# A change to a kernel

A Trainium2 kernel in raw Bass. Each change is traced through the code before it is run; then its result is given, and at the end why.

## The inputs

From the reference program:

~~~python
D_MODEL = 1024
BATCH = 1
SEQ = 512
DEPTH = 1
CTX_LEN = 256
GRID_W = 64
HEAD_DIM = 64
BRANCH_WIDTH = 512
N_BRANCH = 3
A_HEADS = 8
A_KV_HEADS = 2
WINDOW = 128
B_HEADS = 8
B_KV_HEADS = 2
C_HEADS = 4
C_DK = 128
C_DV = 128
CHUNK = 64
BLOCK = 128
D_FF = 2816
CONV_W = 3
ROPE_THETA = 10000.0
AXIS_ROPE_DIM = HEAD_DIM // 2
N_MOD = 6
EPS = 1e-6
NEG_BIG = -1e30
PROJ_SIZES = (A_HEADS * HEAD_DIM, A_KV_HEADS * HEAD_DIM, A_KV_HEADS * HEAD_DIM,
              B_HEADS * HEAD_DIM, B_KV_HEADS * HEAD_DIM, B_KV_HEADS * HEAD_DIM,
              C_HEADS * C_DK, C_HEADS * C_DK, C_HEADS * C_DK, C_HEADS * C_DV, C_HEADS * C_DV,
              N_BRANCH * D_MODEL)
PROJ_WIDTH = sum(PROJ_SIZES)
DEPTH_2 = 2
N_MEM = 256
ROPE_THETA_2 = 500000.0
Q_BLOCK = 128
MLA_HEADS = 8
MLA_NOPE = 64
MLA_ROPE = 32
MLA_V = 64
MLA_Q_LORA = 384
MLA_KV_LORA = 256
SGU_GROUPS = 4
SGU_GROUP_DIM = 64
SGU_WIDTH = SGU_GROUPS * SGU_GROUP_DIM
SGU_CHUNK = 128
DIFF_HEADS = 4
DIFF_QK_DIM = 32
def setup_inputs(seed=0):
    out = dict(first_inputs(seed))
    for name, value in second_inputs(seed + 1).items():
        if name != "x":
            out[name + "_2"] = value
    return out
def setup_inputs(seed=0):
    import zlib
    import numpy as np
    out = dict(_drawn_inputs(seed))
    spreads = {}
    factors = {'norm_mix': 4.802,
     'sink_a': 8.0,
     'qn_b': 8.0,
     'kn_b': 8.0,
     'gn_c': 6.491,
     'b_dw': 4.158,
     'mla_cq_g_2': 8.0,
     'mla_ckv_g_2': 4.38,
     'diff_lam_k1_2': 4.438,
     'diff_lam_k2_2': 3.819,
     'ffn_conv_b_2': 5.833,
     'sgu_norm_g_2': 3.589,
     'sgu_b_s_2': 3.56,
     'diff_sub_g_2': 2.933}
    for name, (base, spread) in spreads.items():
        noise = np.random.default_rng([zlib.crc32(name.encode()), seed]).standard_normal(out[name].shape)
        drawn = base * np.exp(spread * noise) if base else spread * noise
        out[name] = jnp.asarray(drawn.astype(out[name].dtype))
    for name, factor in factors.items():
        out[name] = (out[name] * factor).astype(out[name].dtype)
    return out
~~~

## The kernel

This version passes the check below. Parts that the changes do not touch are left out, as marked.

~~~python
from contextlib import ExitStack
import numpy as np
import concourse.bass as bass
from concourse import mybir
F32 = mybir.dt.float32
F32R = mybir.dt.float32r
I32 = mybir.dt.int32
ALU = mybir.AluOpType
ACT = mybir.ActivationFunctionType
AX = mybir.AxisListType
P = 128
D = 1024
KT = D // P
T = 512
TB = T // P
CT = 256
CB = CT // P
ALLT = CT + T
FF = 2816
FT = FF // P
HD = 64
# ... lines 22 to 32 left out
SLAB = 16
RING = 4
# ... lines 35 to 44 left out
APART = (MOD_TILES - MOD_FIRST) * KT // SLAB + BY_DVE_SLABS
# ... lines 46 to 48 left out
for _name, _n in (("mod", MOD_TILES * KT), ("C", 16 * KT), ("A", QKV_BLOCKS), ("B", QKV_BLOCKS),
                  ("cg", 4 * KT), ("merge", KT * 3 * (KT + 4)), ("out", KT * KT), ("up", 2 * FT * KT),
                  ("down", KT * FT)):
    B1_AT[_name] = _at
    _at += _n
B1_SLABS = _at // SLAB
for _name in B1_AT:
    if _name != "mod":
        B1_AT[_name] -= APART * SLAB
WHOLE_SLABS = B1_AT["C"] // SLAB
assert WHOLE_SLABS * SLAB == B1_AT["C"]
assert _at == B1_SLABS * SLAB
RING_SLABS = B1_SLABS - APART
FRONT = B1_AT["A"] // SLAB
assert B1_AT["A"] % SLAB == 0 and B1_AT["merge"] == (FRONT + 8) * SLAB
MERGE = B1_AT["merge"] // SLAB
GATE_BLOCKS = lambda g: 12 * g
BRANCH_BLOCKS = lambda g: 12 * g + 8
MERGE_PIECES = (
    ((0, GATE_BLOCKS(0), 8), (8, GATE_BLOCKS(1), 4), (12, GATE_BLOCKS(1) + 4, 4)),
    ((0, GATE_BLOCKS(2), 8), (8, GATE_BLOCKS(3), 8)),
    ((0, GATE_BLOCKS(4), 8), (8, GATE_BLOCKS(5), 4), (12, GATE_BLOCKS(5) + 4, 4)),
    ((0, BRANCH_BLOCKS(1), 4), (4, BRANCH_BLOCKS(4), 4), (8, BRANCH_BLOCKS(2), 4), (12, BRANCH_BLOCKS(5), 4)),
# ... lines 72 to 84 stand in the diff
B2_AT["mk"], B2_AT["mv"] = B2_AT["mq"], B2_AT["mq"] + KT * KT
AT_QUERY = B2_AT["mq"] + 6 * SLAB
AT_VALUE = B2_AT["mq"] + 7 * SLAB
assert B2_AT["mk"] % SLAB == 0
for _at in (B1_AT["up"], B2_AT["up"]):
    assert _at % SLAB == 0 and 2 * KT == SLAB
SLABS = B1_SLABS + LAYERS * B2_SLABS
def columns(fields):
    at, places = 0, {}
# ... lines 94 to 110 left out
def build_program(nc, stream, xT_in, ctxT_in, memT_in, pos_in, const_in, axial_in, par1_in, par2_in, out):
    stack = ExitStack()
    with stack:
# ... lines 114 to 117 left out
        def new(scope, name, shape, dt):
            tensor = scope.enter_context(nc.sbuf_tensor(own_name(name), shape, dt))
            place[name] = nc.sbuf_base - int(np.prod(shape[1:])) * 4
            return tensor
        def sb(name, shape, dt=F32):
            return new(stack, name, shape, dt)
        def same_place(name, of, shape, dt, at=0):
            return nc.alloc_sbuf_tensor_at(own_name(name), shape, dt, offset=place[of] + at)
        first_consts, last_consts = slice(0, CONST["levels"]), slice(CONST["freq"], CONST_W)
# ... lines 127 to 135 left out
        def to_grid(scope, name):
            rest = -((nc.sbuf_base + 31) // 32 * 32) % (4 * T)
            if rest:
                scope.enter_context(nc.sbuf_tensor(name, [P, rest // 4], F32))
        to_grid(stack, "grid")
        ring = sb("ring", [P, RING, SLAB, P])
        ring_lo = same_place("ring_lo", "ring", [P, RING, SLAB, P], F32R)
# ... lines 143 to 149 left out
        bank = stack.enter_context(nc.psum_tensor("bank", [P, 8, 512], F32))
# ... lines 151 to 160 left out
        class Signal:
            def __init__(self, role, count, shares=None):
                role = shares or role
                if role not in roles:
                    roles[role] = stack.enter_context(nc.semaphore(role))
                self.sem, self.start = roles[role], used_here.get(role, 0)
                used_here[role] = self.start + count
            def at(self, n):
                return n + self.start
# ... lines 170 to 175 stand in the diff
        class Stream:
            base, fed, begun, pending, rounded, halved = 0, 0, 0, False, 0, 0
            def count(self, slab, turn=0):
                return self.base + slab + 1 + turn
            def loads(self, slab, turn=0):
                return ((self.base + slab) // RING + 1 + turn) * 16
            def begin(self, pe, block, whole):
                slab = block // SLAB
                if slab >= self.begun:
                    assert slab == self.begun
                    if whole:
                        pe.wait_ge(slab_loaded[(self.base + slab) % RING], self.loads(slab))
# ... lines 188 to 191 left out
            def slab(self, slab):
                return ring[:, (self.base + slab) % RING, :, :].rearrange("p b n -> p (b n)")
            def slab_hi(self, slab):
                return ring_hi[:, (self.base + slab) % HI, :, :].rearrange("p b n -> p (b n)")
            def round(self, act, slab, loop=None, j=0, free=False):
                g = self.base + slab + j
                turns, slabs = (0, j) if loop is None else (loop, loop * RING + j)
                act.wait_ge(slab_loaded[g % RING], self.loads(slab + j, turns))
                if loop is None and g == FRONT + 3:
# ... lines 201 to 206 stand in the diff
            def halve(self, dve, slab, loop=None, j=0):
                slabs = j if loop is None else loop * RING + j
                dve.wait_ge(slab_rounded, self.count(slab, slabs) - WHOLE_SLABS)
                lower = ring_lo[:, (self.base + slab + j) % RING, :, :].rearrange("p b n -> p (b n)")
                nc.vector.tensor_tensor(lower, self.slab(slab + j), self.slab_hi(slab + j).bitcast(F32), ALU.subtract)\
                    .then_inc(slab_split, 1)
            def round_to(self, act, slab, last):
                while self.rounded <= min(slab, last - 1):
# ... lines 215 to 220 left out
            def first_two(self, pe, slab):
                assert slab == self.begun and not self.pending
# ... lines 223 to 228 left out
            def parts(self, b, n=1):
                slab, at = divmod(b, SLAB)
                assert at + n <= SLAB
                return (ring_hi[:, (self.base + slab) % HI, at:at + n, :].rearrange("p b n -> p (b n)"),
                        ring_lo[:, (self.base + slab) % RING, at:at + n, :].rearrange("p b n -> p (b n)"))
            def mm_whole(self, pe, b, out, lhsT, start, stop):
                self.begin(pe, b, True)
                slab, at = divmod(b, SLAB)
                w = ring[:, (self.base + slab) % RING, at:at + 4, :].rearrange("p b n -> p (b n)")
# ... lines 238 to 242 left out
            def mm(self, pe, b, n, out, operand, still, start, stop):
# ... lines 244 to 246 left out
                for w, x in ((w_hi, x_hi), (w_hi, x_lo), (w_lo, x_hi)):
                    lhsT, rhs = (w, x) if still else (x, w)
                    ins = nc.tensor.matmul(out, lhsT, rhs, start=start and w is w_hi and x is x_hi, stop=stop and w is w_lo)
# ... lines 250 to 253 left out
            def feed(self, sp, last):
                upto_slab = min(last, self.begun + RING - 1)
                while self.fed < upto_slab:
                    s = self.fed
                    g = self.base + s
                    if g >= RING:
                        sp.wait_ge(slab_begun, g - RING + 2)
                    dst = ring[:, g % RING, :, :].rearrange("p b n -> p (b n)")
                    if g - FRONT in (2, 3):
                        halves = stream[FRONT + APART + 2:FRONT + APART + 6:3]
                        if g - FRONT == 2:
                            src = halves[:, :, 0:KT * P].rearrange("s p n -> p s n")
                            dst = dst.rearrange("p (s n) -> p s n", s=2)
                        else:
                            src = halves[1][:, KT * P:2 * KT * P].rearrange("p (k n) -> p k n", n=P)
                            dst = ring[:, g % RING, 1::2, :]
                            sp.dma_start(ring[:, g % RING, 0::2, :], halves[0][:, KT * P:2 * KT * P].rearrange("p (k n) -> p k n", n=P))\
                                .then_inc(half_slab_loaded, 16)
                    elif 0 <= g - FRONT < 8:
                        src = stream[g + APART + (3 if g - FRONT < 2 else 2 if g - FRONT < 6 else -6)]
                    elif 0 <= g - MERGE < len(MERGE_PIECES):
                        *others, (to, of, n) = MERGE_PIECES[g - MERGE]
                        for o_to, o_of, o_n in others:
                            o_slab, o_at = divmod(o_of, SLAB)
                            sp.dma_start(dst[:, o_to * P:(o_to + o_n) * P], stream[MERGE + APART + o_slab][:, o_at * P:(o_at + o_n) * P])\
                                .then_inc(pieces_loaded[g - MERGE], 16)
                        dst = dst[:, to * P:(to + n) * P]
                        src = stream[MERGE + APART + of // SLAB][:, of % SLAB * P:(of % SLAB + n) * P]
                    elif g < RING_SLABS:
                        src = stream[g if g < WHOLE_SLABS else g + APART]
                    else:
                        place = g + APART
                        n = (g - RING_SLABS) % B2_SLABS - MQ_FIRST
                        if 0 <= n < 6:
                            place += MQ_SLABS
                        elif n == 6:
                            place -= 6
                        elif n in (7, 8):
                            place += MQ_SLABS - 1
# ... lines 293 to 298 stand in the diff
        ws.limit, ws.rounded, ws.halved = RING_SLABS, WHOLE_SLABS, WHOLE_SLABS
        def stage(name, tensor=None, scalar=None, vector=None, gpsimd=None, sync=None):
            with nc.Block() as block:
                if tensor:
                    @block.tensor
                    def _(pe):
                        tensor(pe)
                @block.sync
# ... lines 307 to 327 left out
        class Split:
            def __init__(self, hi, lo, whole=None):
                self.whole, self.hi, self.lo, self.ready, self.waited, self.base, self.by_turns = whole, hi, lo, None, 0, 0, None
            def part(self, pe, k, cols=slice(None)):
                if self.ready is not None and k >= self.waited:
# ... lines 333 to 343 left out
        def linear(name, tiles, banks=8, sync=None, operands=(), last_split=None, norm=None, also=None, pool_also=None, pe_also=None, outs=None, busy=0, by_two=False, lead=None):
            n_act = sum(t[0] == "act" for t in tiles)
            limit = ws.limit if last_split is None else last_split
# ... lines 347 to 358 left out
            four = lead is not None or norm is not None and norm.before and norm.jobs[0]["tiles"] == KT
            def four_tiles(pe):
# ... lines 361 to 364 left out
                def part_of(n, k):
                    products = tiles[n][2]
                    slab, at = divmod(products["at"] + k, SLAB)
# ... lines 368 to 389 left out
            def tensor(pe):
# ... lines 391 to 399 left out
                while n < len(tiles):
# ... lines 401 to 416 left out
                    for k in range(kts):
                        b = products["at"] + k * width
                        for out_ap, operand in zip(outs, products["tokens"]):
                            last = ws.mm(pe, b, width, out_ap, operand(pe, k), products["still"], k == 0, k == kts - 1)
# ... lines 421 to 428 left out
                return tiles[0][2]["at"] // SLAB
# ... lines 430 to 488 left out
        def weights_still(at, kts, x, cols=slice(None), first=0):
            return dict(at=at, kts=kts, width=1, still=True, tokens=[lambda pe, k: x.part(pe, first + k, cols)])
        def weights_moving(at, kts, n, tokens):
            return dict(at=at, kts=kts, width=n, still=False, tokens=tokens)
        def act_copy(dst, func=ACT.Copy, scale=1.0):
            return lambda act, ps: nc.scalar.activation(dst, ps, func, scale=scale)
        def dve_copy(dst):
            return lambda dve, ps: nc.vector.tensor_copy(dst, ps)
        def logs_with_exps(act):
            nc.scalar.preload_act_table_set("natural_log_exp_and_others")
        def root_of_mean(act, dst, sums):
            nc.scalar.activation(dst, sums, ACT.Ln, bias=con("eps", 1), scale=1.0 / D)
            act.drain()
            return nc.scalar.activation(dst, dst, ACT.Exp, scale=-0.5)
        class Norms:
            def __init__(self, jobs, squares, scales, sync=None, loaded=None, splits=None, given=False):
                self.given = 1 if given else 0
                self.jobs, self.squares, self.scales, self.sync = jobs, squares, scales, sync
                self.loaded, self.before = loaded, splits is not None
                self.sum_banks = (6, 7) if self.before else (0, 1)
                self.starts = [sum(j["tiles"] for j in jobs[:n]) for n in range(len(jobs))]
                total = sum(j["tiles"] for j in jobs)
                self.unsquared = jobs[0]["tiles"] if given else 0
                split = sum(j["tiles"] for j in jobs if j["end"] and j["end"][0] == "split")
# ... lines 513 to 517 left out
                self.halved = (jobs[0]["tiles"] + 1) // 2 if splits and jobs[0]["tiles"] == KT and not jobs[0]["end"][3] else 0
# ... lines 519 to 532 left out
            def square(self, act, n, tiles):
# ... lines 534 to 536 left out
                for k in tiles:
                    place_of, used = self.square_at(n, k)
                    if used is not None:
                        act.wait_ge(self.square_summed.sem, self.square_summed.at(used))
                    nc.scalar.activation(place_of, j["src"](k), ACT.Square).then_inc(self.square_ready.sem, 1)
# ... lines 542 to 544 left out
                    self.square(act, 0, range(jobs[0]["tiles"]))
# ... lines 546 to 548 left out
                    more = jobs[n + 1]["tiles"] if n + 1 < len(jobs) else 0
# ... lines 550 to 555 left out
                        act.wait_ge(self.square_summed.sem, self.square_summed.at(starts[n] + j["tiles"] - self.unsquared))
# ... lines 557 to 564 left out
                        for k in range(j["tiles"]):
# ... lines 566 to 582 left out
                    for k in range(j["tiles"]):
# ... lines 584 to 586 left out
                                         start=k == 0, stop=k == j["tiles"] - 1).then_inc(self.square_summed.sem, 1)
            def vector(self, dve):
                uppers = 0
                for n, j in enumerate(self.jobs):
# ... lines 591 to 598 left out
                    for k in range(j["tiles"] + (LAG if split else 0)):
# ... lines 600 to 603 left out
                        if k < j["tiles"]:
                            dst = j["src"](k) if j["end"] and j["end"][0] == "times" else j["out"](k)
                            nc.vector.scalar_tensor_tensor(dst, j["src"](k), j["gain"](k), self.scales[:, n % 2, 0:j["cols"]],
# ... lines 607 to 620 left out
            def gpsimd(self, pool):
# ... lines 622 to 626 left out
                for n, j in enumerate(self.jobs):
                    if j["end"] and j["end"][0] == "times":
                        for k in range(j["tiles"]):
                            pool.wait_ge(self.normed.sem, self.normed.at(self.starts[n] + k + 1))
                            nc.gpsimd.tensor_tensor(j["out"](k), j["end"][1](k), j["src"](k), ALU.mult)
# ... lines 632 to 635 left out
        class PostNorm:
            def __init__(self, gain, raw, squares, scales, by_pool=True, to=None, left=0):
                if not by_pool:
                    self.pool_tiles = ()
                self.to, self.stored = to, Signal("stored", 16 * KT if to is not None else 0)
# ... lines 641 to 681 left out
            def next_sums(self, pe):
                if self.to is not None:
# ... lines 684 to 695 left out
            def next_rms(self, act):
                if self.to is not None:
# ... lines 698 to 706 left out
            def store(self, sp):
                for n in range(KT):
                    self.wait_added(sp, n)
                    sp.dma_start(self.to[:, n, :], xT[:, n, :]).then_inc(self.stored.sem, 16)
                sp.wait_ge(self.stored.sem, self.stored.at(16 * KT))
            def next_squares(self, act):
                if self.to is not None:
# ... lines 714 to 723 left out
            def vector(self, dve, second):
                dve.wait_ge(self.scale_ready.sem, self.scale_ready.at(1))
                for n in range(KT + 1):
                    if n < KT:
                        src = bank[:, n, :] if n else self.raw[:, 0, :]
                        nc.vector.scalar_tensor_tensor(self.raw[:, n, :], src, self.gain(n), self.scale, ALU.mult, ALU.mult)\
# ... lines 730 to 765 left out
        def memory_attention(name, q, k, v, x, out, work):
# ... lines 767 to 788 left out
            def tensor(pe):
# ... lines 790 to 800 left out
                def value_block(b, tb):
                    if b == 0 and tb == 0:
                        pe.wait_ge(tile_read.sem, tile_read.at(2))
                    c = slice(tb * P, (tb + 1) * P)
# ... lines 805 to 807 left out
                def beside(u):
                    while done[0] < upto[u]:
                        if done[0] < VALUES:
                            value_block(*divmod(done[0], 2))
                        else:
                            n, b = divmod(done[0] - VALUES, KT)
                            query_block(n + 2, b)
                        done[0] += 1
                def scores(u):
                    i, tb = divmod(u, TB)
# ... lines 818 to 832 left out
                def values(u):
                    i, tb = divmod(u, TB)
# ... lines 835 to 917 left out
        class Beside:
            def __init__(self, tiles, upto, turns, rounds, table=None, spare=None):
                self.tiles, self.upto, self.turns, self.rounds = tiles, upto, turns, rounds
                self.table, self.spare = table, spare
                self.blocks, self.read = 0, 0
# ... lines 923 to 926 left out
            def products(self, pe, u):
                while self.blocks < self.upto[u]:
                    m, k = divmod(self.blocks, KT)
# ... lines 930 to 934 left out
                    last = ws.mm(pe, self.tiles[m]["at"] + k, 1, bank[:, 7, :], (h_hi[:, k, :], h_lo[:, k, :]), True, k == 0, k == KT - 1)
                    if k == KT - 1:
                        last.then_inc(self.tile_done.sem, 1)
                    self.blocks += 1
            def turn(self, pe, u):
                if u in self.turns:
                    m = self.turns.index(u)
# ... lines 942 to 951 left out
            def sines(self, dve, u):
                if u in self.turns:
                    m = self.turns.index(u)
                    dve.wait_ge(self.turned.sem, self.turned.at(m + 1))
                    nc.vector.tensor_tensor(self.spare, bank[:, 7, :], self.table[:, 1, :], ALU.mult).then_inc(self.by_sin.sem, 1)
            def vector(self, dve, u):
                if u - 1 in self.turns:
                    out = self.tiles[self.turns.index(u - 1)]["out"]
# ... lines 960 to 964 left out
        def paired_attention(name, pairs, unit_of, read_out, work, beside, sink=None):
# ... lines 966 to 985 left out
            def tensor(pe):
# ... lines 987 to 994 left out
                def transposes(u, b):
# ... lines 996 to 1004 left out
                    for x in range(first, end):
                        g, j = divmod(x, units[u]["keys"])
# ... lines 1007 to 1112 left out
        def two_attentions(name, latent, dq, dk, dv, read_latent, read_diff, work, neg_lam):
# ... lines 1114 to 1133 left out
            def place_of(u):
                n, rest = divmod(u, 2 * TB)
# ... lines 1136 to 1294 left out
        def ffn(name, at, h, conv_w, conv_b, func, on_first, gated, work, norm, at_down, x, early, read_outs=(), post=None, sync=None, lead=None):
            EARLY = 2
            per_turn, rest = RING, RING + FT % RING
# ... lines 1298 to 1308 left out
            def loop(eng, body, split=None, between=None):
# ... lines 1310 to 1568 left out
        def mix_and_memory(x, post, memT, mem_hi, mem_lo, k_out, v_out, h_gain, sub_gain, sync):
# ... lines 1570 to 1597 left out
            def tensor(pe):
# ... lines 1599 to 1626 left out
                def first_tiles():
# ... lines 1628 to 1638 left out
                    for half in range(2):
                        pe.wait_ge(slab_split, ws.count(first + half) - WHOLE_SLABS)
# ... lines 1641 to 1835 left out
        def scan_branch(keys, gates, q, v, y, work):
# ... lines 1837 to 1958 left out
            def vector(dve):
# ... lines 1960 to 1969 left out
                def merge(h, l, d):
# ... lines 1971 to 1973 left out
                    def of(half, first, blocks):
# ... lines 1975 to 1978 left out
                    nc.vector.tensor_tensor(k, k, of(t_half[d], 0, nb), ALU.mult).then_inc(merged[d].sem, 1)
# ... lines 1980 to 2192 left out
        def attend(which, b, windowed, qk, k, v, work, beside):
                def unit_of(n, tb):
# ... lines 2195 to 2208 left out
                    blocks = list(range(CB)) + [CB + x for x in range(lo, hi)]
# ... lines 2210 to 2216 left out
        with ExitStack() as s:
# ... lines 2218 to 2270 left out
            tiles = [("act", T, weights_still(at + n * KT, KT, h), act_copy(cq[:, n, :], ACT.Silu)) for n in range(C_HEADS)]
            also = {}
            def row_tiles(r):
                d, n = row_of(r)
                b = at + (4 + r) * KT
                return (("dve", T, weights_still(b, KT, h), dve_copy(z[:, d, n, CT:ALLT])),
                        ("dve", CT, weights_still(b, KT, hc), dve_copy(z[:, d, n, 0:CT])))
# ... lines 2278 to 2309 left out
            norm = Norms([
                dict(src=lambda k: xT[:, k, :], tiles=KT, cols=T, ones=con("ones"), inv=1.0 / D,
                     gain=lambda k: gain_x[:, k, 0:1], out=lambda k: hT[:, k, :],
                     end=("split", split_hi, split_lo, lambda k: mod[:, k, 0:1])),
                dict(src=lambda k: ctxT[:, k, :], tiles=KT, cols=CT, ones=con("ones"), inv=1.0 / D,
# ... lines 2315 to 2318 left out
            ws.limit = after_c + RING - 1
            assert after_c % HI == HI - 1
# ... lines 2321 to 2323 left out
            work["queries"] = ring[:, (after_c + RING - 1) % RING, :, :].rearrange("p (u d a) c -> p u d (a c)", u=2, d=2)
# ... lines 2325 to 2332 left out
            ws.limit = RING_SLABS + RING
# ... lines 2334 to 2343 left out
        with ExitStack() as here:
# ... lines 2345 to 2347 left out
            with ExitStack() as f:
# ... lines 2349 to 2352 left out
                tiles = [("act", T, weights_still(F0 + n * KT, KT, h), act_copy(qkB[:, n, :])) for n in range(4)]
                for at, k in ((F0 + 4 * KT, kA), (F0 + 5 * KT, kB)):
                    tiles.append(("act", T, weights_still(at, KT, h), act_copy(k[:, CT:ALLT])))
                    tiles.append(("act", CT, weights_still(at, KT, hc), act_copy(k[:, 0:CT])))
                values = weights_moving(F0 + 6 * KT, KT, 2, [tokens(tb) for tb in range(CB + TB)])
                tiles += [("dve", 2 * P, values, dve_copy(vab[:, tb, :])) for tb in range(CB + TB)]
                tiles += [("act", T, weights_still(F0 + (8 + n) * KT, KT, h), act_copy(cg[:, n, :], ACT.Silu)) for n in range(C_HEADS)]
                CG = 14
                scan_rows = [(yc[:, n, :], None, p1("gn"), con("ones"), 1.0 / P, n) for n in range(C_HEADS)]
                query_rows = [(qkB[:, n, :], n, qn_scaled[:, :], con("ones64"), 1.0 / HD, n) for n in range(4)]
                key_rows = [(kB[:, CT:ALLT], 6, p1("kn"), con("ones64"), 1.0 / HD, 4),
                            (kB[:, 0:CT], 7, p1("kn"), con("ones64"), 1.0 / HD, 5)]
# ... lines 2365 to 2406 left out
                def turn_rows(pe, which):
                    for t in which:
                        ap, tile = turns[t]
                        if tile is not None:
# ... lines 2411 to 2460 left out
            queries = [dict(at=(FRONT + 6) * SLAB + n * KT, out=qkA[:, n, :], scale=HD ** -0.5) for n in range(4)]
# ... lines 2462 to 2468 left out
        with ExitStack() as here:
# ... lines 2470 to 2489 left out
            def gate_tile(g, at, *before):
                tiles.append(("act", T, weights_still(at, KT, h), act_copy(gates[:, g % 6, :], ACT.Sigmoid)) + before)
            def branch_tile(g, at, first):
                n, b = divmod(g, 3)
                tiles.append(("dve", T, weights_still(at, 4, ys[b]), add_branch(n, b, first, len(tiles) % 2)) +
# ... lines 2495 to 2522 left out
            def load_mod(sp):
                sp.wait_ge(x_again.sem, x_again.at(16))
                for m in range(MOD_GROUPS * KT):
# ... lines 2526 to 2528 left out
                    slab, part = divmod(m, 4)
                    sp.dma_start(mod_w[:, m % MOD_BUFFERS, :], stream[FIRST_SLABS + slab][:, part * 512:(part + 1) * 512])\
                        .then_inc(mod_loaded[m % MOD_BUFFERS].sem, 16)
            def mod_step(dve, m):
                g, k = divmod(m, KT)
# ... lines 2534 to 2568 left out
            def angles(dve, n):
                two_pi = 2 * np.pi
                parts, left = [], two_pi
                for bits in (7, 15):
                    part = np.floor(left * 2.0 ** bits) / 2.0 ** bits
                    parts.append(float(np.float32(part)))
                    left -= parts[-1]
                parts.append(float(np.float32(left)))
# ... lines 2577 to 2601 left out
            linear("out", [("dve", T, weights_still(B1_AT["out"] + n * KT, KT, merged_parts), residual(n)) for n in range(KT)],
# ... lines 2603 to 2606 left out
        def up_down(which, at, func, on_first, conv_w, conv_b, norm_of, down_out=None, post=None, work=None, sync=None, early_of=None, lead_of=None):
            with ExitStack() as here:
                gated = tmp(f"gated{which}", [P, FT, T], here)
                if work is None:
# ... lines 2611 to 2621 left out
        with ExitStack() as here:
            squares = tmp("squaresF", [P, SQUARES, T], here)
            scales = tmp("scalesF", [P, 2, T], here)
            up_down("1", B1_AT, ACT.Silu, False, col(par1, PAR1["conv_w"]), col(par1, PAR1["conv_b"]),
                    lambda h: Norms([dict(src=lambda k: xT[:, k, :], tiles=KT, cols=T, ones=con("ones"), inv=1.0 / D,
# ... lines 2627 to 2632 left out
        phase = stack.enter_context(ExitStack())
# ... lines 2634 to 2637 left out
        mix = tmp("mix", [P, KT, T], phase)
        mix_lo = same_place("mix_lo", "mix", [P, KT, T], F32R)
# ... lines 2640 to 2644 left out
        def one_norm(name, src, gain, out, tiles=KT, cols=T, ones="ones", width=D, end=None):
            return dict(src=src, tiles=tiles, cols=cols, ones=con(ones), inv=1.0 / width, gain=gain, out=out, end=end)
        class Lead:
# ... lines 2648 to 2743 left out
            def columns(self, act, dst):
                act.wait_ge(self.turned.sem, self.turned.at(1))
                nc.scalar.activation(dst, bank[:, 7, 0:TB], ACT.Copy).then_inc(self.column_ready.sem, 1)
            def times_final(self, dve, k):
                nc.vector.scalar_tensor_tensor(xT[:, k, :], xT[:, k, :], self.final_gain(k), self.first_scale, ALU.mult, ALU.mult)
        def layer_body(l, post_before):
# ... lines 2750 to 2757 left out
            with ExitStack() as here:
# ... lines 2759 to 2764 left out
                with ExitStack() as s:
# ... lines 2766 to 2768 left out
                    at = B2_AT["in"]
# ... lines 2770 to 2772 left out
                    def tokens(x, tb, first=0):
                        return lambda pe, k: x.part(pe, first + k, slice(tb * P, (tb + 1) * P))
# ... lines 2775 to 2781 left out
                    def by_scale(dst, factor):
                        return lambda dve, ps: nc.vector.scalar_tensor_tensor(dst, ps, factor, lead.scale, ALU.mult, ALU.mult)
                    def by_column(dst, tb):
                        return lambda dve, ps: nc.vector.tensor_scalar(dst, ps, in_scale[:, tb:tb + 1], None, ALU.mult)
                    tiles = [("dve", T, weights_still(at + n * KT, KT, h), by_scale(*dst)) for n, dst in enumerate(dsts)]
# ... lines 2787 to 2792 left out
                    low_square = [squares2[:, n, :] for n in range(4)] + [mix[:, 5, :]]
                    low_scale = [scales2[:, 1, :], mix[:, 4, :]]
# ... lines 2795 to 2847 left out
                    def rope_one(dve, n):
                        _, raw_ap, _, _, cos, sin = ropes[n]
                        dve.wait_ge(turned_by.sem, turned_by.at(n + 1))
                        nc.vector.tensor_tensor(mix[:, 3 + n % 2, :], bank[:, 6 + n % 2, :], sin, ALU.mult).then_inc(by_sin.sem, 1)
                        nc.vector.tensor_tensor(raw_ap, raw_ap, cos, ALU.mult)
                        dve.drain()
                        nc.vector.tensor_tensor(raw_ap, raw_ap, mix[:, 3 + n % 2, :], ALU.add)
# ... lines 2855 to 2921 left out
                    def gate_out(dve):
                        dve.wait_ge(chunks_mixed.sem, chunks_mixed.at(1))
                        for n in range(2):
                            b = p2("sgu_b", P, n * P).rearrange("p (o n) -> p o n", o=1).to_broadcast([P, TB, P])
                            nc.vector.tensor_tensor(mix[:, 4 + n, :].rearrange("p (b n) -> p b n", b=TB),
                                                    bank[:, 6 + n, :].rearrange("p (b n) -> p b n", b=TB), b, ALU.add)
                        dve.drain()
                        for n in range(2):
                            nc.vector.tensor_tensor(mix[:, 4 + n, :], mix[:, 4 + n, :], u[:, n, :], ALU.mult)
# ... lines 2931 to 2973 left out
                    linear("in2", tiles, lead=lead, banks=6, busy=3, outs=in_outs, sync=load_first if l == 0 else None, also=also,
                           pe_also={4: pe_4, 5: pe_5, 6: lead.turn, 8: low_sums, 9: lambda pe: turn_one(pe, 0),
                                    10: lambda pe: turn_one(pe, 1), 11: lambda pe: turn_one(pe, 2), 12: lambda pe: turn_one(pe, 3),
                                    16: lambda pe: turn_one(pe, 4)})
                    low_q, low_kv = Split(mix_lo[:, 0:3, :], low_lo[:, 0:3, :]), Split(mix_lo[:, 6:8, :], low_lo[:, 3:5, :])
                    tiles = [("act", T, weights_still(B2_AT["uq"] + 3 * n, 3, low_q), act_copy(q[:, n, :], scale=96 ** -0.5))
                             for n in range(8)]
                    def two_keys(m):
                        def read_out(act, ps):
# ... lines 2983 to 2989 stand in the diff
                    values_up = weights_moving(B2_AT["uv"], 2, 4, [tokens(low_kv, tb) for tb in range(TB)])
                    tiles += [("act", 512, values_up, act_copy(v[:, tb, :, :].rearrange("p h n -> p (h n)"))) for tb in range(TB)]
                    def first_beside(dve):
                        gate_scale(dve)
                        rope_one(dve, 5)
                    also = {("dve", n): lambda dve, n=n: rope_one(dve, 5 + n) for n in range(1, 8)}
                    also["dve", 0] = first_beside
                    also.update({("act", 2 + m): lambda act, m=m: rope_keys(act, m) for m in range(4)})
# ... lines 2998 to 3001 left out
                with ExitStack() as a:
# ... lines 3003 to 3008 left out
                    two_attentions("attention", units, dq, dk, dv, lambda t: mix[:, t, :], lambda n: mix[:, 6 + n, :],
                                   (two(raw, 0), two(h_spare, 0), stat, two(raw, 4), h_spare[:, 4:8, :], diff_stat), neg_lam)
            class Memory:
                def __init__(self, dst):
                    self.loaded, self.dst = Signal("memory_loaded", 16), dst
                def issue(self, sp):
                    sp.dma_start(self.dst, memT_in).then_inc(self.loaded.sem, 16)
            with ExitStack() as here:
# ... lines 3017 to 3021 left out
                mix_and_memory(Split(h_hi, mix_lo, mix), PostNorm(lambda n: p2("mix_post", 1, n), raw, squares2, scales2, by_pool=False),
                               memT, mem_hi, mem_lo, lambda j: k[:, j, :],
                               lambda half, tb: v[:, tb, 2 * half:2 * half + 2, :].rearrange("p h n -> p (h n)"),
                               lambda t: p2("mem_pre", 1, t), gain_sub, Memory(memT[:, :, :]))
                memory_attention("memory", raw, k, v, (mem_hi, mem_lo), mix,
                                 (squares2, tmp("probsT3", [P, 2, MEM], here), tmp("stat3", [P, 2, 3, 1], here)))
            memory_post = PostNorm(lambda n: p2("mem_post", 1, n), raw, squares2, scales2, left=4)
            project("mem_out", B2_AT["mo"], Split(h_hi, mix_lo, mix), memory_post)
            up_down("2", B2_AT, ACT.Gelu_apprx_tanh, True, col(par2, PAR2["conv_w"]), col(par2, PAR2["conv_b"]),
                    None,
                    post=lambda: ends.append(PostNorm(lambda n: post_gain[:, n:n + 1], raw, squares2, scales2, to=out if last else None,
                                                      left=0 if last else 4)) or ends[-1],
                    sync=None if last else load_params, work=mix[:, 0:4, :].rearrange("p (u s) n -> p u s n", u=2), early_of="mix",
                    lead_of=lambda gated: Lead(lambda t: p2("ffn_pre", 1, t), lambda m, t: gated[:, KT + t, :], scales2, post=memory_post, turns=False))
        slabs, ends = RING_SLABS, [None]
        for l in range(LAYERS):
            assert ws.begun == slabs
            ws.base, ws.fed, ws.begun, ws.rounded, ws.halved = ws.base + slabs, ws.fed - slabs, 0, ws.rounded - slabs, ws.halved - slabs
            slabs = B2_SLABS
            ws.limit = slabs + (RING if l < LAYERS - 1 else 0)
            layer_body(l, ends[-1])
def constants():
    c = np.zeros((P, CONST_W), np.float32)
    def put(name, a, at=0):
# ... lines 3046 to 3050 left out
    rot = np.zeros((P, P))
# ... lines 3052 to 3054 left out
    rot = np.zeros((P, P))
# ... lines 3056 to 3059 left out
    rot = np.zeros((P, P))
# ... lines 3061 to 3080 left out
    freq = np.zeros((P, 2), np.float32)
    inv = (THETA_2 ** (-np.arange(0, 32, 2, dtype=np.float32) / np.float32(32))).astype(np.float32)
    freq[64:96, 0] = np.tile(inv, 2)
    inv = (THETA_2 ** (-np.arange(0, 16, 2, dtype=np.float32) / np.float32(16))).astype(np.float32)
# ... lines 3085 to 3091 left out
def axial_tables():
    p, n = np.arange(P), np.arange(T)
    half = HD // 4
    inv = (THETA_1 ** (-np.arange(0, 2 * half, 2, dtype=np.float32) / np.float32(2 * half))).astype(np.float32)
    ang = np.concatenate([(n // GRID_W).astype(np.float32)[:, None] * inv, (n % GRID_W).astype(np.float32)[:, None] * inv], 1)
    ang = ang.T[(p % HD) // 2]
    return np.stack([np.cos(ang), np.sin(ang)], 1)
def weight_stream(w):
    blocks = []
    def still(m, cols, tiles=None):
        for c in cols:
            for k in range(m.shape[0] // P):
                blocks.append(m[k * P:(k + 1) * P, c])
    def padded(m, at):
        full = np.zeros((m.shape[0], P), np.float32)
        full[:, at:at + m.shape[1]] = m
        return full
    def moving(m, n):
        for c in range(0, m.shape[1], n * P):
            for k in range(m.shape[0] // P):
                for e in range(n):
                    blocks.append(m[k * P:(k + 1) * P, c + e * P:c + (e + 1) * P])
    def tiles(n, start=0):
        return [slice(start + c * P, start + (c + 1) * P) for c in range(n)]
    moving(w["w_mod"][0], 4)
    w_in = w["w_in"][0]
    pair = [np.r_[g * HD:(g + 1) * HD, (g + 4) * HD:(g + 5) * HD] for g in range(4)]
    still(w_in, tiles(12, 1536))
    moving(w_in[:, 3072:3584], 4)
    for at in (0, 768):
        still(w_in, [at + c for c in pair])
        still(w_in, [slice(at + 512, at + 640), slice(at + 640, at + 768)])
    still(w_in, tiles(4, 3584))
    for n in range(KT):
        for b in range(3):
            still(w_in, [slice(4096 + b * D + n * P, 4096 + b * D + (n + 1) * P)])
            wb = w["w_branch"][0, b]
            if b < 2:
                wb = np.concatenate([wb[c] for c in pair])
            still(wb, tiles(KT)[n:n + 1])
    still(w["w_out"][0], tiles(KT))
    def ffn_blocks(up, down):
        for n in range(FT):
            still(up, [slice(n * P, (n + 1) * P), slice(FF + n * P, FF + (n + 1) * P)])
        moving(down, KT)
    ffn_blocks(w["w_up"][0], w["w_down"][0])
    assert len(blocks) == B1_SLABS * SLAB
    for l in range(LAYERS):
        w_in = w["w_in_2"][l]
        still(w_in, tiles(5))
        still(padded(w_in[:, 640:672], 64), tiles(1))
        still(w_in, tiles(2, 672) + tiles(4, 1184))
        moving(w_in[:, 928:1184], 2)
        moving(w_in[:, 1696:1952], 2)
# ... lines 3146 to 3155 stand in the diff
        moving(w["mem_w_kv_2"][l][:, D:], 4)
        still(w["mem_w_o_2"][l], tiles(KT))
        ffn_blocks(w["ffn_w_up_2"][l], w["ffn_w_down_2"][l])
    assert len(blocks) == SLABS * SLAB
    return np.stack(blocks).reshape(SLABS, SLAB, P, P).transpose(0, 2, 1, 3).reshape(SLABS, P, SLAB * P)
def cols(v):
    return np.asarray(v).reshape(-1, P).T
def conv_cols(w):
    return np.concatenate([cols(tap) for tap in w], 1)
# ... lines 3165 to 3167 left out
def table(places, width, fields):
    t = np.zeros((P, width), np.float32)
# ... lines 3170 to 3172 left out
def host_layout(w):
# ... lines 3174 to 3176 left out
    both = np.stack([cols(w["c"][0]), cols(w["c_ctx"])], 2).reshape(P, 2 * KT)
    par1 = table(PAR1, PAR1_W, dict(
        c=both, b_mod=cols(w["b_mod"][0]), norm_mix=cols(w["norm_mix"][0]), norm_ffn=cols(w["norm_ffn"][0]),
        qn=cols(np.concatenate([w["qn_b"][0]] * 2)), kn=cols(np.concatenate([w["kn_b"][0]] * 2)),
        lb=np.concatenate([cols(w["lb_fwd"][0]), cols(w["lb_bwd"][0])], 1), gn=cols(w["gn_c"][0]),
# ... lines 3182 to 3184 left out
    for l in range(LAYERS):
        lam_init = 0.8 - 0.6 * np.exp(-0.3 * l)
        par2.append(table(PAR2, PAR2_W, dict(
            mix_pre=cols(w["mix_pre_g_2"][l]), mix_post=cols(w["mix_post_g_2"][l]), cq_g=cols(w["mla_cq_g_2"][l]),
            ckv_g=cols(w["mla_ckv_g_2"][l]), sub_g=cols(np.concatenate([w["diff_sub_g_2"][l]] * 2)),
# ... lines 3190 to 3192 left out
            lam=rows(np.concatenate([w[f"diff_lam_{n}_2"][l] for n in ("q1", "k1", "q2", "k2")])),
            lam_init=np.full((P, 1), lam_init, np.float32), one_less_lam=np.full((P, 1), 1.0 - lam_init, np.float32),
            sgu_g=rows(w["sgu_norm_g_2"][l]),
            sgu_b=np.concatenate([np.repeat(w["sgu_b_s_2"][l][2 * n:2 * n + 2], 64, 0) for n in range(2)], 1),
            sgu_w=w["sgu_w_s_2"][l].transpose(2, 0, 1).reshape(P, 4 * P))))
    return {"stream": weight_stream(w), "xT": features_first(w["x"]), "ctxT": features_first(w["ctx"]),
            "memT": features_first(w["mem_2"]), "pos": w["positions_2"], "const": constants(), "axial": axial_tables(), "par1": par1,
            "par2": np.stack(par2)}
# ... lines 3201 to 3211 left out
~~~

## The check

Each version is built for the chip and then run in the instruction-level simulator with its race detector on. The run must end, and the outputs must be finite and agree with the reference within bounds. A version can fail by a data race, a semaphore race, a deadlock, NaN or inf, wrong values, a read of memory that it has not written, or a refusal by the build. The simulator fills memory that was never written with NaN and refuses most reads of bytes that still belong to an earlier tile.

## Change 1, to the kernel above

~~~diff
--- before.py
+++ after.py
@@ -72,13 +72,15 @@
     ((0, BRANCH_BLOCKS(0), 4), (4, BRANCH_BLOCKS(3), 4), (8, GATE_BLOCKS(6), 8)))
 B2_AT = {}
 _at = 0
-for _name, _n in (("in", 16 * KT), ("uq", 8 * 3), ("uk", 4 * 2), ("uv", 4 * 2), ("unused", SLAB // 2), ("mix", KT * KT),
+for _name, _n in (("in", 16 * KT), ("uq", 8 * 3), ("uk", 8 * 2), ("uv", 4 * 2), ("mix", KT * KT),
                   ("mq", KT * KT), ("mk", KT * KT), ("mv", KT * KT), ("mo", KT * KT),
                   ("up", 2 * FT * KT), ("down", KT * FT)):
     B2_AT[_name] = _at
     _at += _n
 B2_SLABS = _at // SLAB
 assert _at == B2_SLABS * SLAB and B2_SLABS % RING == 0
+KEY_SLABS = tuple((B2_AT["uk"] + 8 * m) // SLAB for m in range(2))
+assert all((B2_AT["uk"] + 8 * m) // SLAB == (B2_AT["uk"] + 8 * m + 7) // SLAB for m in range(2))
 KV_SLABS = 2 * KT * KT // SLAB
 MQ_SLABS = KT * KT // SLAB
 MQ_FIRST = B2_AT["mq"] // SLAB
@@ -170,6 +172,7 @@
         slab_loaded = [stack.enter_context(nc.semaphore(f"slab_loaded{r}")) for r in range(RING)]
         half_slab_loaded = stack.enter_context(nc.semaphore("half_slab_loaded"))
         pieces_loaded = [stack.enter_context(nc.semaphore(f"pieces_loaded{m}")) for m in range(len(MERGE_PIECES))]
+        keys_loaded = stack.enter_context(nc.semaphore("keys_loaded"))
         slab_begun = stack.enter_context(nc.semaphore("slab_begun"))
         slab_rounded = stack.enter_context(nc.semaphore("slab_rounded"))
         slab_split = stack.enter_context(nc.semaphore("slab_split"))
@@ -201,6 +204,9 @@
                     act.wait_ge(half_slab_loaded, 16)
                 if loop is None and 0 <= g - MERGE < len(MERGE_PIECES):
                     act.wait_ge(pieces_loaded[g - MERGE], 16 * (len(MERGE_PIECES[g - MERGE]) - 1))
+                layer, at = divmod(g - RING_SLABS, B2_SLABS)
+                if loop is None and layer >= 0 and at in KEY_SLABS:
+                    act.wait_ge(keys_loaded, 64 * (2 * layer + KEY_SLABS.index(at) + 1))
                 if not free and g >= WHOLE_SLABS + HI:
                     act.wait_ge(slab_begun, self.count(slab, slabs) + (1 - HI))
                 nc.scalar.activation(self.slab_hi(slab + j), self.slab(slab + j), ACT.Copy).then_inc(slab_rounded, 1)
@@ -293,6 +299,16 @@
                         elif 9 <= n < KV_SLABS + MQ_SLABS:
                             place -= KV_SLABS
                         src = stream[place]
+                        if n + MQ_FIRST in KEY_SLABS:
+                            half = KEY_SLABS.index(n + MQ_FIRST)
+                            first = (B2_AT["uk"] + 8 * half) % SLAB
+                            for head in range(4):
+                                of = src[:, (first + 2 * head) * P:(first + 2 * head + 2) * P].rearrange("p (k n) -> p k n", k=2)
+                                to = first + head // 2 * 2
+                                sp.dma_start(ring[:, g % RING, to:to + 2, head % 2 * HD:head % 2 * HD + HD], of[:, :, 0:HD])\
+                                    .then_inc(keys_loaded, 16)
+                            rest = slice((SLAB - first - 8) * P, (SLAB - first) * P)
+                            dst, src = dst[:, rest], src[:, rest]
                     sp.dma_start(dst, src).then_inc(slab_loaded[g % RING], 16)
                     self.fed += 1
         ws = Stream()
@@ -2983,7 +2999,7 @@
                             nc.scalar.activation(k[0:HD, 2 * m, :], ps[0:HD, :], ACT.Copy)
                             return nc.scalar.activation(k[0:HD, 2 * m + 1, :], ps[HD:P, :], ACT.Copy)
                         return read_out
-                    tiles += [("act", T, weights_still(B2_AT["uk"] + 2 * m, 2, low_kv), two_keys(m)) for m in range(4)]
+                    tiles += [("act", T, weights_still(B2_AT["uk"] + m // 2 * 8 + m % 2 * 2, 2, low_kv), two_keys(m)) for m in range(4)]
                     def rope_keys(act, m):
                         for n in (2 * m, 2 * m + 1):
                             nc.scalar.activation(k[HD:P, n, :], low[HD:P, 5, :], ACT.Copy)
@@ -3146,10 +3162,9 @@
         uq, ukv = w["mla_w_uq_2"][l], w["mla_w_ukv_2"][l]
         for h in range(8):
             still(padded(uq[:, h * 96:(h + 1) * 96], 0), tiles(1))
-        for h in range(0, 8, 2):
-            still(np.concatenate([ukv[:, e * P:e * P + 64] for e in (h, h + 1)], 1), tiles(1))
+        for h in range(8):
+            still(padded(ukv[:, h * P:h * P + 64], 0), tiles(1))
         moving(np.concatenate([ukv[:, h * P + 64:(h + 1) * P] for h in range(8)], 1), 4)
-        blocks.extend([np.zeros((P, P), np.float32)] * (SLAB // 2))
         still(w["w_mix_out_2"][l], tiles(KT))
         still(w["mem_w_q_2"][l], tiles(KT))
         still(w["mem_w_kv_2"][l], tiles(KT))
~~~

### Trace

1. The hunks in order.
   - `B2_AT`: `uk` grows from 8 to 16 blocks and the 8 `unused` blocks go. `KEY_SLABS` and an assert are new.
   - Semaphore `keys_loaded`, a single one.
   - `Stream.round`: ACT also waits on `keys_loaded` for slabs in `KEY_SLABS`.
   - `Stream.feed`: four DMAs for head halves into `ring`, each adding 16 to `keys_loaded`; the remaining 8 blocks go by the ordinary DMA on `slab_loaded[g % RING]`.
   - `tiles`: key weights are read at `uk + m // 2 * 8 + m % 2 * 2`.
   - `weight_stream`: each head's 64 key columns are padded to 128, two blocks a head, and the zero filler goes.

2. Layout. `in` takes 0..127, `uq` 128..151, `uk` 152..167, `uv` 168..175, and `mix` starts at 176. Before, `uk` was 152..159, `uv` 160..167, filler 168..175, and `mix` 176. The total is unchanged, so the divisibility assert holds. `KEY_SLABS` = (152//16, 160//16) = (9, 10). The new assert compares 152//16 with 159//16 (9, 9) and 160//16 with 167//16 (10, 10), so it holds. The stream has 16 + 8 blocks where it had 8 + 8 + 8, so the length assert holds.

3. Do the DMAs put the right bytes in place? `mq` starts at 240, so `MQ_FIRST` = 15 and `n + MQ_FIRST` is the slab number in the layer. For slab 9, `n` = -6, no `place` adjustment applies, `half` = 0, `first` = 8. Head 0 reads blocks 8, 9, columns 0..63, and writes ring blocks 8, 9, columns 0..63. Head 1 reads blocks 10, 11 and writes blocks 8, 9, columns 64..127. Head 2 reads 12, 13 into 10, 11 left; head 3 reads 14, 15 into 10, 11 right. `rest` covers blocks 0..7, the tail of `uq`. For slab 10, `first` = 0, heads 4..7 land in blocks 0..3 and `rest` covers 8..15, which is `uv`. The five destinations are disjoint, with equal shapes [128, 2, 64] for each key DMA.

4. Do the products read those places? m = 0, 1, 2, 3 gives 152, 154, 160, 162: slab 9 blocks 8 and 10, slab 10 blocks 0 and 2. `ws.mm` reads k = 0 and 1 from each. These are heads (0,1), (2,3), (4,5), (6,7), as `two_keys(m)` expects. `values_up` takes 168 and 172, width 4, so `at + n` is 12 and 16, inside slab 10. Slabs are begun in order 8, 9, 10, 11. The values are right if the loads have landed.

5. Ring blocks 12..15 of slab 9 and 4..7 of slab 10 receive no DMA. Yet ACT's `nc.scalar.activation(self.slab_hi(...), self.slab(...), ACT.Copy)` and the DVE subtract cover the whole slab. Are those bytes unwritten or racing? The slot held slab 5 (or 6), whose full load and `ring_lo` residuals wrote them, finite. The order is: DVE write, `slab_split`, PE, `slab_begun`, SP's wait, DMA, `slab_loaded`, ACT. No product reads those blocks. Closed by `sp.wait_ge(slab_begun, g - RING + 2)` followed by ACT's `slab_loaded` wait.

6. Counts on `keys_loaded`. Layer 0 slab 9 waits for 64 * 1 = 64; slab 10 for 128; layer 1 for 192 and 256. Each slab adds 4 * 16 = 64, so every threshold is eventually reached and no deadlock comes from it. In block 1 `layer` is negative except for the first few prefetched slabs, which are not keys. No round in this kernel is looped.

7. Does 64 mean that slab 9's four DMAs have landed? The question is whether slab 10's DMAs can already be adding. With g counted in the layer from base 0, SP issues slab 9 after `slab_begun` >= 7 and slab 10 after `slab_begun` >= 8. `count(slab)` is slab + 1, so the second wait means only that PE has begun slab 7. PE at slab 7 depends on the rounding and splitting of slab 7, not on the load or rounding of slab 9. SP itself never waits on `keys_loaded` or `slab_loaded` in `feed`. So slab 10's four key DMAs may be issued while slab 9's are still in flight and before ACT's wait for 64.

8. Could the queue order save it? Both sets leave from SP. The Trainium skill's DMA page says completion is not FIFO per issuing engine, and that two DMAs in flight sharing one semaphore let a later one's early engine completions fill the count, so each in-flight slot needs its own semaphore. Thus, by the count of `keys_loaded` alone, 48 from slab 9 plus 16 from slab 10, or partial sums of single increments, can meet 64. ACT could then round blocks 8..11 of slab 9 before all are written, unless another wait covers them.

9. Does the neighbouring wait on `slab_loaded[g % RING]` close this? It counts only the `rest` DMA of slab 9, a separate transfer issued after the key DMAs; whether its completion also covers theirs is left open here. The per-slot `slab_loaded` is different: slab g + 4 on the same semaphore is issued only after PE has begun slab g + 2 or later, which implies that slab g's wait passed. Here the two users are adjacent slabs, one apart, within a ring of four. Slab 10's wait for 128 is sound, as all eight DMAs must be complete. Between layers the gap is long and ordered by `slab_begun`.

10. Could ACT's own free-slot wait order slab 10's issue after slab 9's wait? It makes ACT wait for PE, in the direction opposite to the one needed. `HI`'s value is left out, but no value of it makes SP wait for ACT's round of slab 9. The four DMAs inside one slab share a semaphore harmlessly, being waited as a whole.

11. Weighing. Addresses, values, shapes and totals agree, and the stale blocks are ordered and unused. What remains open is the wait for 64 (and 192 in layer 1), which increments of the next slab's key DMAs may meet if slab 9's `slab_loaded` wait does not cover its own. Real timing may well give right numbers, but a race detector judges the ordering. The expected first failure is a semaphore race on `keys_loaded`; the matching data race on `ring` is its consequence.

Verdict before the run: it fails with a semaphore race (chance of passing: 10 in 100).

### Result

The version read memory that it had not written, or went out of bounds.

~~~text
RuntimeError: Attempt to read data for sbuf tensor ring (id: 16) accessed memory that's potentially conflicting with
  - ring_lo_49 (line 127, 
~~~

## Trying a fix

The message refuses a read through `ring` of bytes that still belong to `ring_lo_49`; its line 127 belongs to that second tensor, and the rest is cut. `feed` writes only blocks 0 to 11 of slab 9 and blocks 0 to 3 and 8 to 15 of slab 10. Blocks 12 to 15 and 4 to 7 keep residuals that `halve` wrote through `ring_lo`, but `round` reads the whole slab. Step 5 saw this and closed it on ordering and finiteness, neither of which hands the bytes back to `ring`. Narrowing `rest` to eight blocks set it off. A sixth load per slab fills the gap and leaves every whole-slab reader unchanged. Steps 7 and 8 also leave a doubt whether slab 10's increments can meet slab 9's wait on `keys_loaded`, so each half gets its own semaphore.

~~~diff
--- before.py
+++ after.py
@@ -173,5 +173,5 @@
         half_slab_loaded = stack.enter_context(nc.semaphore("half_slab_loaded"))
         pieces_loaded = [stack.enter_context(nc.semaphore(f"pieces_loaded{m}")) for m in range(len(MERGE_PIECES))]
-        keys_loaded = stack.enter_context(nc.semaphore("keys_loaded"))
+        keys_loaded = [stack.enter_context(nc.semaphore(f"keys_loaded{m}")) for m in range(len(KEY_SLABS))]
         slab_begun = stack.enter_context(nc.semaphore("slab_begun"))
         slab_rounded = stack.enter_context(nc.semaphore("slab_rounded"))
@@ -207,5 +207,5 @@
                 layer, at = divmod(g - RING_SLABS, B2_SLABS)
                 if loop is None and layer >= 0 and at in KEY_SLABS:
-                    act.wait_ge(keys_loaded, 64 * (2 * layer + KEY_SLABS.index(at) + 1))
+                    act.wait_ge(keys_loaded[KEY_SLABS.index(at)], 80 * (layer + 1))
                 if not free and g >= WHOLE_SLABS + HI:
                     act.wait_ge(slab_begun, self.count(slab, slabs) + (1 - HI))
@@ -307,5 +307,7 @@
                                 to = first + head // 2 * 2
                                 sp.dma_start(ring[:, g % RING, to:to + 2, head % 2 * HD:head % 2 * HD + HD], of[:, :, 0:HD])\
-                                    .then_inc(keys_loaded, 16)
+                                    .then_inc(keys_loaded[half], 16)
+                            spare = slice((first + 4) * P, (first + 8) * P)
+                            sp.dma_start(dst[:, spare], src[:, spare]).then_inc(keys_loaded[half], 16)
                             rest = slice((SLAB - first - 8) * P, (SLAB - first) * P)
                             dst, src = dst[:, rest], src[:, rest]
~~~

Every byte of both slabs is now written through `ring` before `round` reads it: the spare blocks are 12 to 15 and 4 to 7, disjoint from the other loads and finite. Five loads of 16 give 80 per half and layer. Layer 1 reuses each semaphore only after `slab_begun` shows PE far past layer 0's wait. One more semaphore is needed. The left-out lines, above all other readers or loaders of slabs, are the remaining risk, and it looks small. Chance of passing: 85 in 100.

The patched version passed the check.

The run confirms that the refusal is gone and no race is reported; no run tested the split of `keys_loaded` alone, and the patched version was not run on a chip. The patch cures the gap by loading every block, giving up four blocks' less traffic per key slab. By the printed lines, narrowing the reads in `round` and `halve` to the loaded blocks should also serve, but it was not run. Step 9's "slab g + 2" is off: the wait shows g + 1 begun.

## Why change 1 failed

The check's rule decides: it refuses most reads of bytes that still belong to an earlier tile, used or not, and ACT's copy of the whole slab is such a read. Before the change one DMA rewrote all 16 blocks of the slot. By the code, only the checker objects to this gap: the stale residuals are finite, ordered, and no product reads them (not run on a chip). For the semaphore, the DMA page warns that two DMAs in flight on one semaphore can fill each other's count.

The trace in hindsight. Step 5 went wrong. It found the exact blocks and asked the right question, then took an ordering wait for an answer. It assumed that old, finite, unused data may be read. The printed alias `ring_lo = same_place("ring_lo", "ring", ...)`, the whole-slab read in `round`, and the check's own statement showed the refusal before the run, on every schedule.

Step 9 has an off-by-one: slab g + 4 waits for `slab_begun` of g + 2, which by `count` means that slab g + 1 was begun, not g + 2. That slab g's wait has passed still follows.

The second fault suspected in steps 7 and 8 is likely none: by the Trainium skill's DMA page an engine's increment lands only after its earlier writes, and ACT waits for the later `rest` load first; no run shows the fault. The patched version leaves no such question between slabs 9 and 10, since each half counts its own five loads on `keys_loaded[half]`. Step 11 ranked that possible race above a certain refusal.

To carry over. When a change splits a whole-slab load into pieces, add up the destination blocks and compare them with everything later read under that name, including bytes no product uses. Where the slot has an alias, an ordering wait does not replace the missing write.
